# A change to a kernel

A Trainium2 kernel in Tile. Each change is traced through the code before it is run; then its result is given, and at the end why.

## The inputs

From the reference program:

~~~python
D_MODEL = 1024
BATCH = 1
SEQ = 1024
DEPTH = 1
CHUNK = 64
N_MIXERS = 2
N_SSM_LAYERS = (DEPTH + N_MIXERS - 1) // N_MIXERS
N_ATTN_LAYERS = DEPTH // N_MIXERS
SSM_EXPAND = 2
SSM_D_INNER = SSM_EXPAND * D_MODEL
SSM_HEAD_DIM = 64
SSM_HEADS = SSM_D_INNER // SSM_HEAD_DIM
SSM_GROUPS = 8
SSM_HPG = SSM_HEADS // SSM_GROUPS
SSM_STATE = 128
SSM_CONV = 4
SSM_CONV_DIM = SSM_D_INNER + 2 * SSM_GROUPS * SSM_STATE
SSM_IN_DIM = SSM_D_INNER + SSM_CONV_DIM + SSM_HEADS
DIFF_HEAD_DIM = 64
DIFF_HEADS = D_MODEL // (2 * DIFF_HEAD_DIM)
DIFF_V_DIM = 2 * DIFF_HEAD_DIM
Q_BLOCK = 128
FF_DIM = 4 * D_MODEL
DEEPNORM_ALPHA = (2 * DEPTH) ** 0.25
DEEPNORM_BETA = (8 * DEPTH) ** -0.25
EPS = 1e-5
kernel_name = "hybrid_ssd_diffattn_deepnorm_adaln"
_first_inputs = setup_inputs
_narrow_inputs = setup_inputs
~~~

The reference program's inputs, by name, type and shape:

~~~text
x: float32 [1, 1024, 1024]
c: float32 [1, 1024]
ada_w: float32 [1, 1024, 6144]
ada_b: float32 [1, 6144]
ln1_g: float32 [1, 1024]
ln1_b: float32 [1, 1024]
ln2_g: float32 [1, 1024]
ln2_b: float32 [1, 1024]
mlp_w1: float32 [1, 1024, 4096]
mlp_w2: float32 [1, 4096, 1024]
ssm_w_in: float32 [1, 1024, 6176]
ssm_conv_w: float32 [1, 4, 4096]
ssm_conv_b: float32 [1, 4096]
ssm_dt_bias: float32 [1, 32]
ssm_a_log: float32 [1, 32]
ssm_d: float32 [1, 32]
ssm_norm_w: float32 [1, 2048]
ssm_w_out: float32 [1, 2048, 1024]
attn_w_qkv: float32 [0, 1024, 3072]
attn_lq1: float32 [0, 64]
attn_lk1: float32 [0, 64]
attn_lq2: float32 [0, 64]
attn_lk2: float32 [0, 64]
attn_subln_w: float32 [0, 128]
attn_w_out: float32 [0, 1024, 1024]
~~~

## The kernel

This version passes the check below.

~~~python
import math
from contextlib import ExitStack
import concourse.bass as bass
import concourse.tile as tile
from concourse import mybir
from concourse.masks import make_identity
from concourse._compat import with_exitstack
F32 = mybir.dt.float32
F32R = mybir.dt.float32r
AF = mybir.ActivationFunctionType
ALU = mybir.AluOpType
PSUM = bass.MemoryType.PSUM
DRAM = bass.MemoryType.DRAM
P = 128
D = 1024
S = 1024
KT = D // P
NG = 8
HPG = 4
NH = 32
HD = 64
DI = 2048
FF = 4096
NF = FF // P
C = 128
NC = S // C
ALPHA = 2.0 ** 0.25
EPS = 1e-5
@with_exitstack
def trunk(ctx: ExitStack, tc: tile.TileContext, a: dict, out: bass.AP):
    nc = tc.nc
    vec, act, pool, pe, sp = nc.vector, nc.scalar, nc.gpsimd, nc.tensor, nc.sync
    dram = ctx.enter_context(tc.tile_pool(name="dram", bufs=1, space=DRAM))
    y_dram = [dram.tile([P, S], F32, name=f"y_dram{k}", tag=f"y_dram{k}") for k in range(DI // P)]
    a_dram = dram.tile([NC * NH, C], F32, name="a_dram")
    con = ctx.enter_context(tc.tile_pool(name="con", bufs=1))
    def const(shape, name, dt=F32):
        return con.tile(shape, dt, name=name, tag=name)
    phA = ExitStack()
    ca = phA.enter_context(tc.tile_pool(name="ca", bufs=1, reuse_waits="tile"))
    def consta(shape, name, dt=F32):
        return ca.tile(shape, dt, name=name, tag=name)
    c_sb = consta([P, KT], "c_sb")
    sp.dma_start(c_sb, a["c"])
    adab = consta([P, 6, KT], "adab")
    sp.dma_start(adab, a["ada_b_cols"])
    ident = const([P, P], "ident")
    make_identity(nc, ident)
    ones = consta([P, P], "ones")
    vec.memset(ones, 1.0)
    ones_r = consta([P, P], "ones_r", F32R)
    vec.tensor_copy(ones_r, ones)
    triu = consta([P, P], "triu")
    pool.affine_select(triu, ones, pattern=[[1, P]], compare_op=ALU.is_ge, fill=0.0, base=0, channel_multiplier=-1)
    trils = consta([P, P], "trils")
    pool.affine_select(trils, ones, pattern=[[-1, P]], compare_op=ALU.is_ge, fill=0.0, base=-1, channel_multiplier=1)
    ii = consta([2 * NH, NH], "ii")
    vec.tensor_copy(ii[0:NH, :], ident[0:NH, 0:NH])
    vec.tensor_copy(ii[NH:2 * NH, :], ident[NH:2 * NH, NH:2 * NH])
    eps_c = const([P, 1], "eps_c")
    vec.memset(eps_c, EPS)
    csil = consta([P, KT], "csil")
    act.activation(csil, c_sb, AF.Silu)
    mod2 = const([P, 2, KT], "mod2")
    g1b = const([P, D], "g1b")
    g2b = const([P, D], "g2b")
    ln1c = const([P, 2, KT], "ln1c")
    h2s = const([P, KT], "h2s")
    h2b = const([P, KT], "h2b")
    psm = ctx.enter_context(tc.tile_pool(name="psm", bufs=2, space=PSUM))
    mod1 = consta([P, KT, 2], "mod1")
    convw = consta([P, 32, 4], "convw")
    convb = consta([P, 32], "convb")
    dcol = consta([P, DI // P], "dcol")
    nwcol = consta([P, DI // P], "nwcol")
    dtb = consta([P, NH], "dtb")
    nega = consta([P, NH], "nega")
    dt = consta([P, NC, NH], "dt")
    acs = consta([P, NC, NH], "acs")
    wend = consta([P, NC, NH], "wend")
    dcb = consta([P, NC, NH], "dcb")
    hp = phA.enter_context(tc.tile_pool(name="hp", bufs=1, reuse_waits="tile"))
    hh = hp.tile([P, KT, S], F32R, name="hh", tag="hh")
    hl = hp.tile([P, KT, S], F32R, name="hl", tag="hl")
    wp = phA.enter_context(tc.tile_pool(name="wp", bufs=2, reuse_waits="tile"))
    queue = {}
    def load_behind(dst, src):
        with tc.issue_after(queue["head"]):
            sp.dma_start(dst, src)
    def split(src, hi, lo, e_hi, e_lo):
        if e_hi is act:
            act.copy(hi, src)
        else:
            e_hi.tensor_copy(hi, src)
        e_lo.tensor_tensor(lo, src, hi.bitcast(F32), op=ALU.subtract)
    def passes(xh, xl, wh, wl):
        return ((wh, xh), (wl, xh), (wh, xl))
    def load_w(t):
        raw = wp.tile([P, KT, P], F32, name="wraw", tag="wraw", bufs=4)
        load_behind(raw, a["w_in"][t])
        hi = wp.tile([P, KT, P], F32R, name="whi", tag="whi")
        lo = wp.tile([P, KT, P], F32R, name="wlo", tag="wlo")
        split(raw, hi, lo, act, pool)
        return hi, lo
    def proj(t):
        hi, lo = load_w(t)
        ps = psm.tile([P, 2, 512], F32, name="mm", tag="mm")
        for hf in range(2):
            ts = slice(hf * 512, hf * 512 + 512)
            for k in range(KT):
                for i, (w_, x_) in enumerate(((hi, hh), (lo, hh), (hi, hl))):
                    pe.matmul(ps[:, hf, :], lhsT=w_[:, k, :], rhs=x_[:, k, ts],
                              start=(k == 0 and i == 0), stop=(k == KT - 1 and i == 2))
        return ps
    def conv(ps, ct, dst, tmp=None):
        src = ps.rearrange("p a b -> p (a b)")
        if tmp is None:
            act.activation(dst, src, AF.Identity, scale=convw[:, ct, 3:4], bias=convb[:, ct:ct + 1])
        else:
            act.copy(tmp, src)
            src = tmp
            vec.tensor_scalar(dst, src, convw[:, ct, 3:4], convb[:, ct:ct + 1], op0=ALU.mult, op1=ALU.add)
        for j in range(1, 4):
            vec.scalar_tensor_tensor(dst[:, j:S], src[:, 0:S - j], convw[:, ct, 3 - j:4 - j], dst[:, j:S],
                                     op0=ALU.mult, op1=ALU.add)
        act.activation(dst, dst, AF.Silu)
    sbA = ExitStack()
    gp = sbA.enter_context(tc.tile_pool(name="gp", bufs=2, side="right", reuse_waits="tile"))
    hd = ExitStack()
    psh = hd.enter_context(tc.tile_pool(name="psh", bufs=1, space=PSUM))
    hdp = hd.enter_context(tc.tile_pool(name="hdp", bufs=2, reuse_waits="tile"))
    hring = gp.tile([P, 2, S], F32, name="hring", tag="zt", bufs=1)
    hps = [psm.tile([P, 2, 512], F32, name="mm", tag="mm") for _ in range(2)]
    hps.append(psh.tile([P, 2, 512], F32, name="mmh", tag="mmh"))
    for j in range(KT):
        ada = hdp.tile([P, KT, 2 * P], F32, name="ada", tag="ada", bufs=3)
        for q in range(4 if j == 0 else 1):
            n = 2 if j == 0 else KT
            sp.dma_start(ada[:, q * n:(q + 1) * n, :], a["ada_a"][j][:, q * n:(q + 1) * n, :])
        xt = hdp.tile([P, S], F32, name="xt", tag="xt", bufs=3)
        sp.dma_start(xt, a["xT"][j])
        wr = hdp.tile([P, 3 * P], F32, name="wr", tag="wr")
        queue["head"] = sp.dma_start(wr, a["w_head"][j]).ins
        if j == 0:
            sp.dma_start(convw, a["conv_w"])
            sp.dma_start(convb, a["conv_b"])
        wh = hdp.tile([P, 3 * P], F32R, name="wh", tag="wh")
        wl = hdp.tile([P, 3 * P], F32R, name="wl", tag="wl")
        split(wr, wh, wl, act, pool)
        acc = hdp.tile([P, 2, 2 * P], F32, name="macc", tag="macc")
        for k in range(KT):
            av_ = acc[:, k % 2, :]
            if k < 2:
                vec.tensor_scalar(av_, ada[:, k, :], csil[:, k:k + 1], None, op0=ALU.mult)
            else:
                vec.scalar_tensor_tensor(av_, ada[:, k, :], csil[:, k:k + 1], av_, op0=ALU.mult, op1=ALU.add)
        pm = psh.tile([P, 2], F32, name="pm", tag="pm", bufs=2)
        for i in range(2):
            for q in range(2):
                pe.matmul(pm[:, i:i + 1], lhsT=acc[:, q, i * P:(i + 1) * P], rhs=ones[:, 0:1],
                          start=(q == 0), stop=(q == 1))
        vec.tensor_scalar(mod1[:, j, 0:1], pm[:, 0:1], adab[:, 1, j:j + 1], 1.0, op0=ALU.add, op1=ALU.add)
        vec.tensor_scalar(mod1[:, j, 1:2], pm[:, 1:2], adab[:, 0, j:j + 1], None, op0=ALU.add)
        hf32 = hring[:, j % 2, :]
        act.activation(hh[:, j, :], xt, AF.Identity, scale=mod1[:, j, 0:1], bias=mod1[:, j, 1:2])
        act.activation(hf32, xt, AF.Identity, scale=mod1[:, j, 0:1], bias=mod1[:, j, 1:2])
        (vec if j % 2 == 0 else pool).tensor_tensor(hl[:, j, :], hf32, hh[:, j, :].bitcast(F32), op=ALU.subtract)
        for n in range(3):
            for hf in range(2):
                ts = slice(hf * 512, hf * 512 + 512)
                for i, (w_, x_) in enumerate(((wh, hh), (wl, hh), (wh, hl))):
                    pe.matmul(hps[n][:, hf, :], lhsT=w_[:, n * P:(n + 1) * P], rhs=x_[:, j, ts],
                              start=(j == 0 and i == 0), stop=(j == KT - 1 and i == 2))
    for dst, name in ((dcol, "d"), ):
        load_behind(dst[0:64, :], a["ssm_d"][0:1, :].partition_broadcast(64).squeeze(1))
        load_behind(dst[64:128, :], a["ssm_d"][1:2, :].partition_broadcast(64).squeeze(1))
    load_behind(nwcol, a["norm_w"])
    sp.dma_start(dtb, a["dt_bias"].partition_broadcast(P).squeeze(1))
    sp.dma_start(nega, a["a_log"].partition_broadcast(P).squeeze(1))
    load_behind(ln1c, a["ln1_cols"])
    wdr = hdp.tile([P, KT, NH], F32, name="wdr", tag="wdr", bufs=1)
    sp.dma_start(wdr, a["w_dt"])
    wd = hdp.tile([P, KT, 2 * NH], F32R, name="wd", tag="wd", bufs=1)
    split(wdr, wd[:, :, 0:NH], wd[:, :, NH:2 * NH], vec, vec)
    def new_group():
        return dict(
            B=gp.tile([P, S], F32, name="Bt", tag="Bt"),
            C=gp.tile([P, S], F32, name="Ct", tag="Ct"),
            x=gp.tile([P, 2, S], F32, name="xs", tag="xs"),
            y=[None, None],
        )
    groups = [new_group()]
    for ps, ct, dst in zip(hps, (16, 24, 0), (groups[0]["B"], groups[0]["C"], groups[0]["x"][:, 0, :])):
        conv(ps, ct, dst, hdp.tile([P, S], F32, name="ctmp", tag="ada", bufs=3))
    dtv = hdp.tile([2 * NH, S], F32, name="dtv", tag="xt", bufs=3)
    for hf in range(2):
        ts = slice(hf * 512, hf * 512 + 512)
        pd = psh.tile([2 * NH, 512], F32, name="pd", tag="pm", bufs=2)
        for k in range(KT):
            for i, x_ in enumerate((hh, hl)):
                pe.matmul(pd, lhsT=wd[:, k, :], rhs=x_[:, k, ts],
                          start=(k == 0 and i == 0), stop=(k == KT - 1 and i == 1))
        act.copy(dtv[:, ts], pd)
    pdt = psh.tile([P, NC, NH], F32, name="pdt", tag="pm", bufs=2)
    for c in range(NC):
        pe.matmul(pdt[:, c, :], lhsT=dtv[:, c * C:(c + 1) * C], rhs=ii, start=True, stop=True)
    scr = hdp.tile([P, 8, NC, NH], F32, name="scr", tag="ada", bufs=3)
    names = []
    def small(name):
        names.append(name)
        return scr[:, len(names) - 1]
    v = small("v")
    vec.tensor_tensor(v, pdt, dtb.unsqueeze(1).broadcast_to([P, NC, NH]), op=ALU.add)
    e = small("e")
    vec.scalar_tensor_tensor(e, v, -1.0, v, op0=ALU.mult, op1=ALU.max)
    act.activation(e, e, AF.Exp, scale=-1.0)
    den = small("den")
    vec.tensor_scalar(den, e, 2.0, None, op0=ALU.add)
    vec.reciprocal(den, den)
    vec.tensor_tensor(e, e, den, op=ALU.mult)
    s2 = small("s2")
    vec.tensor_tensor(s2, e, e, op=ALU.mult)
    pl = small("pl")
    vec.tensor_scalar(pl, s2, 1.0 / 15.0, None, op0=ALU.mult)
    for q in (13, 11, 9, 7, 5, 3):
        vec.scalar_tensor_tensor(pl, pl, 1.0 / q, s2, op0=ALU.add, op1=ALU.mult)
    vec.scalar_tensor_tensor(pl, pl, 1.0, e, op0=ALU.add, op1=ALU.mult)
    vec.tensor_scalar(v, v, 0.0, None, op0=ALU.max)
    vec.scalar_tensor_tensor(dt, pl, 2.0, v, op0=ALU.mult, op1=ALU.add)
    act.activation(nega, nega, AF.Exp)
    av = small("av")
    vec.scalar_tensor_tensor(av, dt, -1.0, nega.unsqueeze(1).broadcast_to([P, NC, NH]), op0=ALU.mult, op1=ALU.mult)
    avf = av.rearrange("p a b -> p (a b)")
    for lhs, dst, fn in ((triu, acs, AF.Copy), (trils, wend, AF.Exp), (ones, dcb, AF.Exp)):
        pa = psh.tile([P, NC * NH], F32, name="pa", tag="pm", bufs=2)
        pe.matmul(pa, lhsT=lhs, rhs=avf, start=True, stop=True)
        if fn == AF.Copy:
            vec.tensor_copy(dst.rearrange("p a b -> p (a b)"), pa)
        else:
            act.activation(dst.rearrange("p a b -> p (a b)"), pa, fn)
    acsf = acs.rearrange("p a b -> p (a b)")
    pat = psh.tile([P, 2, P], F32, name="pat", tag="pm", bufs=2)
    for i in range(2):
        pe.transpose(pat[:, i, :], acsf[:, i * P:(i + 1) * P], identity=ident)
    at = scr[:, 7].rearrange("p a b -> p (a b)").rearrange("p (i l) -> p i l", i=2)
    vec.tensor_copy(at, pat)
    sp.dma_start(a_dram.rearrange("(i p) l -> p i l", p=P), at)
    hd.close()
    ssp = sbA.enter_context(tc.tile_pool(name="ssp", bufs=2, reuse_waits="tile"))
    pss = sbA.enter_context(tc.tile_pool(name="pss", bufs=1, space=PSUM, reuse_waits="tile"))
    def ssd_chunk(g, c):
        G = groups[g]
        ts = slice(c * C, (c + 1) * C)
        hs = slice(g * HPG, (g + 1) * HPG)
        last = c == NC - 1
        if c % 4 == 0:
            G["y"][c // 4] = ssp.tile([P, 2, 512], F32, name="y", tag="y", bufs=3)
        yt = G["y"][c // 4]
        ar = ssp.tile([P, HPG, C], F32, name="ar", tag="ar")
        r0 = c * NH + g * HPG
        sp.dma_start(ar, a_dram[r0:r0 + HPG, :].partition_broadcast(P))
        px = pss.tile([P, 512], F32, name="px", tag="px")
        pe.transpose(px[:, 0:P], G["x"][:, 0, ts], identity=ident)
        pe.transpose(px[:, P:2 * P], G["x"][:, 1, ts], identity=ident)
        if not last:
            pe.transpose(px[:, 2 * P:3 * P], G["B"][:, ts], identity=ident)
        pe.matmul(px[:, 3 * P:4 * P], lhsT=G["B"][:, ts], rhs=G["C"][:, ts], start=True, stop=True)
        X = ssp.tile([P, HPG, HD], F32, name="X", tag="X")
        vec.tensor_tensor(X, px[:, 0:2 * P].rearrange("p (h d) -> p h d", h=HPG),
                          dt[:, c, hs].unsqueeze(2).broadcast_to([P, HPG, HD]), op=ALU.mult)
        cbm = ssp.tile([P, C], F32, name="cbm", tag="cbm")
        vec.tensor_tensor(cbm, px[:, 3 * P:4 * P], triu, op=ALU.mult)
        if not last:
            bt = ssp.tile([P, P], F32, name="bt", tag="bt")
            act.copy(bt, px[:, 2 * P:3 * P])
            xd = ssp.tile([P, HPG, HD], F32, name="xd", tag="xd")
            pool.tensor_tensor(xd, X, wend[:, c, hs].unsqueeze(2).broadcast_to([P, HPG, HD]), op=ALU.mult)
        dec = ssp.tile([P, HPG, C], F32, name="dec", tag="dec")
        for h in range(HPG):
            vec.tensor_scalar(dec[:, h, :], ar[:, h, :], acs[:, c, g * HPG + h:g * HPG + h + 1], 0.0,
                              op0=ALU.subtract, op1=ALU.min)
        act.activation(dec, dec, AF.Exp)
        vec.tensor_tensor(dec, dec, cbm.unsqueeze(1).broadcast_to([P, HPG, C]), op=ALU.mult)
        if c > 0:
            ea = ssp.tile([P, HPG, C], F32, name="ea", tag="ea")
            act.activation(ea, ar, AF.Exp)
            pool.tensor_tensor(ea, ea, G["C"][:, ts].unsqueeze(1).broadcast_to([P, HPG, C]), op=ALU.mult)
        py = pss.tile([P, 2, C], F32, name="py", tag="py")
        H = G.get("H")
        for j in range(2):
            for i in range(2):
                h = 2 * j + i
                pe.matmul(py[i * HD:(i + 1) * HD, j, :], lhsT=X[:, h, :], rhs=dec[:, h, :],
                          start=True, stop=(c == 0))
            if c > 0:
                for i in range(2):
                    h = 2 * j + i
                    pe.matmul(py[i * HD:(i + 1) * HD, j, :], lhsT=H[:, h, :], rhs=ea[:, h, :],
                              start=False, stop=True)
        for j in range(2):
            o = (c % 4) * C
            vec.scalar_tensor_tensor(yt[:, j, o:o + C], G["x"][:, j, ts], dcol[:, 2 * g + j:2 * g + j + 1],
                                     py[:, j, :], op0=ALU.mult, op1=ALU.add)
        if not last:
            pst = pss.tile([P, HPG, HD], F32, name="pst", tag="pst")
            pe.matmul(pst.rearrange("p h d -> p (h d)"), lhsT=bt, rhs=xd.rearrange("p h d -> p (h d)"),
                      start=True, stop=True)
            hn = ssp.tile([P, HPG, HD], F32, name="hn", tag="hn")
            if c == 0:
                vec.tensor_copy(hn, pst)
            else:
                vec.tensor_tensor(hn, H, dcb[:, c, hs].unsqueeze(2).broadcast_to([P, HPG, HD]), op=ALU.mult)
                vec.tensor_tensor(hn, hn, pst, op=ALU.add)
            G["H"] = hn
    def gate(g, T):
        G = groups[g]
        yt = G["y"][T]
        ts = slice(T * 512, T * 512 + 512)
        gt = yt
        pool.tensor_tensor(gt, yt, G["z"][:, :, ts], op=ALU.mult)
        s0 = ssp.tile([P, 512], F32, name="s0", tag="s0")
        s1 = ssp.tile([P, 512], F32, name="s1", tag="s1")
        act.activation(s0, gt[:, 0, :], AF.Square)
        sq = act.activation(s1, gt[:, 1, :], AF.Square)
        with tc.issue_after(sq.ins):
            act.preload_act_table_set("natural_log_exp_and_others")
        vec.tensor_tensor(s0, s0, s1, op=ALU.add)
        sh = ssp.tile([P, 512], F32R, name="sh", tag="sh")
        sl = ssp.tile([P, 512], F32R, name="sl", tag="sl")
        split(s0, sh, sl, vec, vec)
        pr = pss.tile([P, 512], F32, name="pr", tag="pr")
        pe.matmul(pr, lhsT=ones_r, rhs=sh, start=True, stop=False)
        pe.matmul(pr, lhsT=ones_r, rhs=sl, start=False, stop=True)
        m = ssp.tile([P, 512], F32, name="m", tag="s1")
        vec.tensor_scalar(m, pr, 1.0 / 256.0, EPS, op0=ALU.mult, op1=ALU.add)
        r = ssp.tile([P, 512], F32, name="r", tag="sl")
        act.activation(r, m, AF.Ln)
        act.activation(r, r, AF.Exp, scale=-0.5)
        q = ssp.tile([P, 512], F32, name="q", tag="s0")
        act.activation(q, r, AF.Square)
        vec.tensor_tensor(q, m, q, op=ALU.mult)
        vec.scalar_tensor_tensor(r, q, 3.0, r, op0=ALU.subtract, op1=ALU.mult)
        for j in range(2):
            vec.scalar_tensor_tensor(gt[:, j, :], gt[:, j, :], nwcol[:, 2 * g + j:2 * g + j + 1], r,
                                     op0=ALU.mult, op1=ALU.mult)
            sp.dma_start(y_dram[2 * g + j][:, ts], gt[:, j, :])
    def mods_block(b):
        acc = ssp.tile([P, 512], F32, name="mac", tag="mac", bufs=1)
        for kq in range(4):
            ad = ssp.tile([P, 2, 512], F32, name="adr", tag="adr", bufs=1)
            sp.dma_start(ad, a["ada_r"][b, kq])
            for i in range(2):
                k = kq * 2 + i
                if k == 0:
                    vec.tensor_scalar(acc, ad[:, 0, :], csil[:, 0:1], None, op0=ALU.mult)
                else:
                    vec.scalar_tensor_tensor(acc, ad[:, i, :], csil[:, k:k + 1], acc, op0=ALU.mult, op1=ALU.add)
        pm = pss.tile([P, 512], F32, name="pmr", tag="pr")
        if b < 4:
            for i in range(4):
                pe.matmul(pm[:, i:i + 1], lhsT=acc[:, i * P:(i + 1) * P], rhs=ones[:, 0:1], start=True, stop=True)
            w, o = b // 2, (b % 2) * 4
            vec.tensor_tensor(mod2[:, w, o:o + 4], pm[:, 0:4], adab[:, 3 + w, o:o + 4], op=ALU.add)
        else:
            pe.matmul(pm, lhsT=ones, rhs=acc, start=True, stop=True)
            dst = (g1b if b < 6 else g2b)[:, (b % 2) * 512:(b % 2) * 512 + 512]
            vec.tensor_tensor(dst, pm, dst, op=ALU.add)
    load_behind(g1b, a["ada_b_rows"][0:1, :].partition_broadcast(P).squeeze(1))
    load_behind(g2b, a["ada_b_rows"][1:2, :].partition_broadcast(P).squeeze(1))
    vec.tensor_scalar(nwcol, nwcol, -0.5, None, op0=ALU.mult)
    def emit_z(g, j):
        if j == 0:
            groups[g]["z"] = gp.tile([P, 2, S], F32, name="zt", tag="zt", bufs=1)
        ps = proj(2 * g + j)
        act.activation(groups[g]["z"][:, j, :], ps.rearrange("p a b -> p (a b)"), AF.Silu)
    work = []
    def pop(n):
        for _ in range(min(n, len(work))):
            work.pop(0)()
    debt = 0.0
    slots = []
    for g in range(NG):
        slots += [("B", g, 0), ("C", g, 0), ("x", g, 0), ("x", g, 1)]
        if g > 0:
            slots += [("z", g - 1, 0), ("z", g - 1, 1)]
    slots += [("z", NG - 1, 0), ("z", NG - 1, 1)]
    slots = slots[3:]
    for n, (kind, g, j) in enumerate(slots):
        if kind == "B":
            groups.append(new_group())
        if kind == "z":
            emit_z(g, j)
            if j == 1:
                work += [lambda g=g: gate(g, 0), lambda g=g: gate(g, 1)]
        else:
            base = {"B": 32 + g, "C": 40 + g, "x": 16 + 2 * g + j}[kind]
            ps = proj(base)
            conv(ps, base - 16, groups[g]["x"][:, j, :] if kind == "x" else groups[g][kind])
            if kind == "x" and j == 1:
                work += [lambda g=g, c=c: ssd_chunk(g, c) for c in range(NC)]
        if n % 5 == 0 and n // 5 < 8:
            mods_block(n // 5)
        debt += 2.0 if g == NG - 1 else 10.0 / 6.0
        pop(int(debt))
        debt -= int(debt)
    pop(len(work))
    sbA_close = sbA.close
    sbA_close()
    phA.close()
    ps2 = ctx.enter_context(tc.tile_pool(name="ps2", bufs=2, space=PSUM, reuse_waits="tile"))
    per = ctx.enter_context(tc.tile_pool(name="per", bufs=1, side="right", reuse_waits="tile"))
    h2h = per.tile([P, KT, S], F32R, name="h2h", tag="h2h")
    h2l = per.tile([P, KT, S], F32R, name="h2l", tag="h2l")
    res = per.tile([P, NC, D], F32, name="res", tag="res")
    def rstd_of(pl_, var, n, nm):
        m = pl_.tile([P, n], F32, name="rm" + nm, tag="rm" + nm)
        vec.tensor_scalar(m, var, EPS, None, op0=ALU.add)
        r = pl_.tile([P, n], F32, name="rr" + nm, tag="rr" + nm)
        act.activation(r, m, AF.Ln)
        act.activation(r, r, AF.Exp, scale=-0.5)
        q = pl_.tile([P, n], F32, name="rq" + nm, tag="rq" + nm)
        vec.tensor_tensor(q, r, r, op=ALU.mult)
        vec.tensor_tensor(q, q, m, op=ALU.mult)
        vec.tensor_scalar(q, q, -0.5, 1.5, op0=ALU.mult, op1=ALU.add)
        vec.tensor_tensor(r, r, q, op=ALU.mult)
        return r
    def stats(pl_, src, mv, nm):
        st = pl_.tile([P, 2, 6], F32, name="st" + nm, tag="st" + nm)
        for i in range(2):
            vec.bn_stats(st[:, i, :], src[:, i * 512:(i + 1) * 512])
        vec.bn_aggr(mv, st.rearrange("p a b -> p (a b)"))
    lnp = ctx.enter_context(tc.tile_pool(name="lnp", bufs=1, reuse_waits="tile"))
    lg = lnp.tile([P, D], F32, name="lg", tag="lg")
    lbb = lnp.tile([P, D], F32, name="lbb", tag="lbb")
    ob = ExitStack()
    ob_pool = ob.enter_context(tc.tile_pool(name="ob", bufs=2, side="right", reuse_waits="tile"))
    yp0 = ExitStack()
    yp0_pool = yp0.enter_context(tc.tile_pool(name="yp0", bufs=1, reuse_waits="tile"))
    vec.scalar_tensor_tensor(h2s, mod2[:, 1, :], 1.0, ln1c[:, 0, :], op0=ALU.add, op1=ALU.mult)
    vec.scalar_tensor_tensor(h2b, mod2[:, 1, :], 1.0, ln1c[:, 1, :], op0=ALU.add, op1=ALU.mult)
    vec.tensor_tensor(h2b, h2b, mod2[:, 0, :], op=ALU.add)
    def ln1(T, sts):
        mv = lnp.tile([P, 4, 2], F32, name="mv", tag="mv")
        for t in range(4):
            vec.bn_aggr(mv[:, t, :], sts[t].rearrange("p a b -> p (a b)"))
        r = rstd_of(lnp, mv[:, :, 1], 4, "1")
        for t in range(4):
            row = res[:, T * 4 + t, :]
            vec.tensor_scalar(row, row, mv[:, t, 0:1], r[:, t:t + 1], op0=ALU.subtract, op1=ALU.mult)
        ts = slice(T * 512, T * 512 + 512)
        for k in range(KT):
            if k % 2 == 0:
                pt = ps2.tile([P, 2, 512], F32, name="mm2", tag="mm2")
            for t in range(4):
                pe.transpose(pt[:, k % 2, t * P:(t + 1) * P], res[:, T * 4 + t, k * P:(k + 1) * P], identity=ident)
            h2 = lnp.tile([P, 512], F32, name="h2", tag="h2", bufs=2)
            act.activation(h2, pt[:, k % 2, :], AF.Identity, scale=h2s[:, k:k + 1], bias=h2b[:, k:k + 1])
            split(h2, h2h[:, k, ts], h2l[:, k, ts], vec, vec if k % 2 == 0 else pool)
    def residual(T):
        for t in range(4):
            row = res[:, T * 4 + t, :]
            vec.tensor_tensor(row, row, lg, op=ALU.mult)
            vec.tensor_tensor(row, row, lbb, op=ALU.add)
    KL = 2
    def y_tiles(T, k, yp):
        if T == 1 and k < KT:
            return h2h[:, k, 512:1024], h2l[:, k, 512:1024]
        return [yp.tile([P, 512], F32R, name=f"y{i}_{k}", tag=f"y{i}_{k}") for i in range(2)]
    def out_pass(T, Dh, yt, yp, sts):
        ds_ = slice(Dh * 512, Dh * 512 + 512)
        po = [psm.tile([P, 2, 512], F32, name="mm", tag="mm") if Dh == 0 else
              ps2.tile([P, 2, 512], F32, name="mm2", tag="mm2") for _ in range(2)]
        ws = []
        for k in range(16):
            wr = ob_pool.tile([P, 512], F32, name="owr", tag="owr", bufs=3)
            sp.dma_start(wr, a["w_out"][k][:, ds_])
            wh = ob_pool.tile([P, 512], F32R, name="owh", tag="owh", bufs=3)
            wl = ob_pool.tile([P, 512], F32R, name="owl", tag="owl", bufs=3)
            split(wr, wh, wl, act, pool)
            ws.append((wh, wl))
            if Dh == 0:
                yr = ob_pool.tile([P, 512], F32, name="yr", tag="yr")
                sp.dma_start(yr, y_dram[k][:, T * 512:T * 512 + 512])
                yt.append(y_tiles(T, k, yp))
                split(yr, yt[k][0], yt[k][1], act, vec)
            ks = [k] if k < 16 - KL else range(16 - KL, 16) if k == 15 else []
            for t in range(4):
                sl = slice(t * P, (t + 1) * P)
                for k_ in ks:
                    (wh_, wl_), (yh_, yl_) = ws[k_], yt[k_]
                    for i, (l_, r_) in enumerate(((yh_, wh_), (yh_, wl_), (yl_, wh_))):
                        pe.matmul(po[t // 2][:, t % 2, :], lhsT=l_[:, sl], rhs=r_,
                                  start=(k_ == 0 and i == 0), stop=(k_ == 15 and i == 2))
            if Dh == 0 and k % 4 == 0:
                t = T * 4 + k // 4
                sp.dma_start(res[:, t, :], a["x"][t])
        for t in range(4):
            tm = ob_pool.tile([P, 512], F32, name="tm", tag="tm", bufs=2)
            vec.tensor_tensor(tm, po[t // 2][:, t % 2, :], g1b[:, ds_], op=ALU.mult)
            row = res[:, T * 4 + t, ds_]
            vec.scalar_tensor_tensor(row, row, ALPHA, tm, op0=ALU.mult, op1=ALU.add)
            if Dh == 0:
                sts.append(lnp.tile([P, 2, 6], F32, name="st1", tag="st1", bufs=8))
            vec.bn_stats(sts[t][:, Dh, :], row)
    yt, sts = [], []
    out_pass(0, 0, yt, yp0_pool, sts)
    sp.dma_start(lg, a["ln_rows"][0:1, :].partition_broadcast(P).squeeze(1))
    sp.dma_start(lbb, a["ln_rows"][1:2, :].partition_broadcast(P).squeeze(1))
    vec.tensor_scalar(lg, lg, ALPHA, None, op0=ALU.mult)
    vec.tensor_scalar(lbb, lbb, ALPHA, None, op0=ALU.mult)
    out_pass(0, 1, yt, yp0_pool, sts)
    yp0.close()
    mpa = ctx.enter_context(tc.tile_pool(name="mpa", bufs=2, reuse_waits="tile"))
    def load1(f):
        w1r = mpa.tile([P, KT, P], F32, name="w1r", tag="w1r")
        sp.dma_start(w1r, a["w1"][f])
        wh = mpa.tile([P, KT, P], F32R, name="w1h", tag="w1h")
        wl = mpa.tile([P, KT, P], F32R, name="w1l", tag="w1l")
        split(w1r, wh, wl, act, pool)
        return wh, wl
    ln1(0, sts)
    residual(0)
    with tc.tile_pool(name="yp1", bufs=1, reuse_waits="tile") as yp1:
        yt, sts = [], []
        out_pass(1, 0, yt, yp1, sts)
        w1s = [load1(0), load1(1)]
        out_pass(1, 1, yt, yp1, sts)
    ob.close()
    mp = ctx.enter_context(tc.tile_pool(name="mp", bufs=2, reuse_waits="tile"))
    u = {}
    w2 = {}
    def load2(f, eng=vec):
        w2r = mp.tile([P, D], F32, name="w2r", tag="w2r")
        sp.dma_start(w2r, a["w2"][f])
        eng.tensor_tensor(w2r, w2r, g2b, op=ALU.mult)
        if f < NF - 1:
            w2h = mp.tile([P, D], F32R, name="w2h", tag="w2h", bufs=3)
            w2l = mp.tile([P, D], F32R, name="w2l", tag="w2l", bufs=3)
        else:
            w2h = mpa.tile([P, D], F32R, name="w1h", tag="w1h")
            w2l = mpa.tile([P, D], F32R, name="w1l", tag="w1l")
        split(w2r, w2h, w2l, act, pool)
        w2[f] = (w2h, w2l)
    def up(f, w1, halves):
        wh, wl = w1
        n = len(halves)
        ps = psm.tile([P, 2, 512], F32, name="mm", tag="mm")
        for hf in halves:
            ts = slice(hf * 512, hf * 512 + 512)
            for k in range(KT):
                for i, (w_, x_) in enumerate(((wh, h2h), (wl, h2h), (wh, h2l))):
                    pe.matmul(ps[:, hf, :], lhsT=w_[:, k, :], rhs=x_[:, k, ts],
                              start=(k == 0 and i == 0), stop=(k == KT - 1 and i == 2))
        if halves[0] == 0:
            pl_, tg = (mp, ("uh", "ul")) if f < NF - 1 else (mpa, ("w1h", "w1l"))
            u[f] = [pl_.tile([P, S], F32R, name=t_, tag=t_, bufs=3 if f < NF - 1 else 2) for t_ in tg]
        r = mp.tile([P, S], F32, name="r", tag="r")
        cs = slice(halves[0] * 512, halves[-1] * 512 + 512)
        act.activation(r[:, cs], ps[:, halves[0]:halves[-1] + 1, :].rearrange("p a b -> p (a b)"), AF.Relu)
        vec.tensor_tensor(r[:, cs], r[:, cs], r[:, cs], op=ALU.mult)
        split(r[:, cs], u[f][0][:, cs], u[f][1][:, cs], act, vec)
    def down(fs, toks, final=False):
        for t in toks:
            sl = slice(t * P, (t + 1) * P)
            po = ps2.tile([P, 2, 512], F32, name="mm2", tag="mm2")
            for n, f in enumerate(fs):
                (uh, ul), (w2h, w2l) = u[f], w2[f]
                for Dh in range(2):
                    ds_ = slice(Dh * 512, Dh * 512 + 512)
                    for i, (l_, r_) in enumerate(((uh, w2h), (uh, w2l), (ul, w2h))):
                        pe.matmul(po[:, Dh, :], lhsT=l_[:, sl], rhs=r_[:, ds_],
                                  start=(n == 0 and i == 0), stop=(n == len(fs) - 1 and i == 2))
            row = res[:, t, :]
            vec.tensor_tensor(row, row, po.rearrange("p a b -> p (a b)"), op=ALU.add)
            if final:
                mv = mp.tile([P, 2], F32, name="mv2", tag="mv2")
                stats(mp, row, mv, "2")
                r = rstd_of(mp, mv[:, 1:2], 1, "2")
                if t % 2 == 0 and t < NC - 2:
                    mr = mp.tile([P, 1], F32, name="mr", tag="mr")
                    vec.scalar_tensor_tensor(mr, mv[:, 0:1], -1.0, r, op0=ALU.mult, op1=ALU.mult)
                    act.activation(row, row, AF.Identity, scale=r, bias=mr)
                    pool.tensor_tensor(row, row, lg, op=ALU.mult)
                    pool.tensor_tensor(row, row, lbb, op=ALU.add)
                else:
                    vec.scalar_tensor_tensor(row, row, mv[:, 0:1], lg, op0=ALU.subtract, op1=ALU.mult)
                    vec.scalar_tensor_tensor(row, row, r, lbb, op0=ALU.mult, op1=ALU.add)
                sp.dma_start(out[t], row)
    def load(f):
        w = load1(f)
        load2(f)
        return w
    both, lo4, hi4 = (0, 1), range(4), range(4, 8)
    ln1(1, sts)
    load2(0, pool)
    load2(1, pool)
    up(0, w1s[0], (0,))
    up(1, w1s[1], (0,))
    down((0, 1), lo4)
    up(0, w1s[0], (1,))
    up(1, w1s[1], (1,))
    residual(1)
    sp.dma_start(lg, a["ln_rows"][2:3, :].partition_broadcast(P).squeeze(1))
    sp.dma_start(lbb, a["ln_rows"][3:4, :].partition_broadcast(P).squeeze(1))
    up(2, load(2), both)
    down((0, 1), hi4)
    for f in range(3, NF):
        up(f, load(f), both)
        if f % 2 == 0 and f < NF - 2:
            down((f - 2, f - 1), range(NC))
    down((NF - 4, NF - 3, NF - 2, NF - 1), range(NC), final=True)
def kernel(**inputs):
    import numpy as np
    import concourse.bacc as _bacc
    import concourse.tile as _tile
    from concourse import mybir as _mybir
    from concourse.bass_utils import run_bass_kernel_spmd as _run
    g = {k: np.asarray(v) for k, v in inputs.items()}
    x = g["x"][0]
    ada_w, ada_b = g["ada_w"][0], g["ada_b"][0].reshape(6, D)
    aw = ada_w.reshape(KT, P, 6, D)
    ada_a = aw[:, :, [1, 0], :].reshape(KT, P, 2, KT, P).transpose(3, 1, 0, 2, 4).reshape(KT, P, KT, 2 * P)
    ada_r = aw[:, :, [3, 4, 2, 5], :].reshape(4, 2, P, 8, 512).transpose(3, 0, 2, 1, 4)
    w_in = g["ssm_w_in"][0]
    wt = w_in[:, :6144].reshape(KT, P, 48, P).transpose(2, 1, 0, 3)
    arrays = {
        "xT": x.T.reshape(KT, P, S),
        "x": x.reshape(NC, P, D),
        "c": g["c"][0].reshape(KT, P).T,
        "ada_a": ada_a,
        "ada_r": ada_r,
        "ada_b_cols": ada_b.reshape(6, KT, P).transpose(2, 0, 1),
        "ada_b_rows": ada_b[[2, 5]],
        "w_in": wt,
        "w_head": wt[[32, 40, 16]].transpose(2, 1, 0, 3).reshape(KT, P, 3 * P),
        "w_dt": w_in[:, 6144:].reshape(KT, P, NH).transpose(1, 0, 2),
        "conv_w": g["ssm_conv_w"][0].reshape(4, 32, P).transpose(2, 1, 0),
        "conv_b": g["ssm_conv_b"][0].reshape(32, P).T,
        "ssm_d": g["ssm_d"][0].reshape(16, 2).T,
        "norm_w": g["ssm_norm_w"][0].reshape(16, P).T,
        "dt_bias": g["ssm_dt_bias"][0].reshape(1, NH),
        "a_log": g["ssm_a_log"][0].reshape(1, NH),
        "w_out": g["ssm_w_out"][0].reshape(16, P, D),
        "ln1_cols": np.stack([g["ln1_g"][0], g["ln1_b"][0]]).reshape(2, KT, P).transpose(2, 0, 1),
        "ln_rows": np.stack([g["ln1_g"][0], g["ln1_b"][0], g["ln2_g"][0], g["ln2_b"][0]]),
        "w1": g["mlp_w1"][0].reshape(KT, P, NF, P).transpose(2, 1, 0, 3),
        "w2": g["mlp_w2"][0].reshape(NF, P, D),
    }
    nc = _bacc.Bacc("TRN2", target_bir_lowering=False, num_devices=1)
    feeds, aps = {}, {}
    for name, arr in arrays.items():
        arr = np.ascontiguousarray(arr)
        feeds[f"in_{name}_dram"] = arr
        aps[name] = nc.dram_tensor(f"in_{name}_dram", arr.shape, _mybir.dt.from_np(arr.dtype), kind="ExternalInput").ap()
    out = nc.dram_tensor("out_0_dram", (NC, P, D), F32, kind="ExternalOutput").ap()
    with _tile.TileContext(nc, schedule_with_timeline_sim=True) as tc:
        trunk(tc, aps, out)
    r = _run(nc, [feeds], core_ids=[0])
    return r.results[0]["out_0_dram"].reshape(1, S, D)
~~~

## The check

Each version is built for the chip and then run in the instruction-level simulator with its race detector on. The run must end, and the outputs must be finite and agree with the reference within bounds. A version can fail by a data race, a semaphore race, a deadlock, NaN or inf, wrong values, a read of memory that it has not written, or a refusal by the build. The simulator fills memory that was never written with NaN and refuses most reads of bytes that still belong to an earlier tile. Tile gives a tile its slot at its first write; tiles of one tag take their slots in the order in which the code first writes them, while other ready work may be reordered; a deadlock over slots is found when the kernel is built.

## Change 1, to the kernel above

~~~diff
--- before.py
+++ after.py
@@ -41,9 +41,9 @@
     def consta(shape, name, dt=F32):
         return ca.tile(shape, dt, name=name, tag=name)
     c_sb = consta([P, KT], "c_sb")
-    sp.dma_start(c_sb, a["c"])
+    act.dma_start(c_sb, a["c"])
     adab = consta([P, 6, KT], "adab")
-    sp.dma_start(adab, a["ada_b_cols"])
+    act.dma_start(adab, a["ada_b_cols"])
     ident = const([P, P], "ident")
     make_identity(nc, ident)
     ones = consta([P, P], "ones")
@@ -54,9 +54,11 @@
     pool.affine_select(triu, ones, pattern=[[1, P]], compare_op=ALU.is_ge, fill=0.0, base=0, channel_multiplier=-1)
     trils = consta([P, P], "trils")
     pool.affine_select(trils, ones, pattern=[[-1, P]], compare_op=ALU.is_ge, fill=0.0, base=-1, channel_multiplier=1)
-    ii = consta([2 * NH, NH], "ii")
-    vec.tensor_copy(ii[0:NH, :], ident[0:NH, 0:NH])
-    vec.tensor_copy(ii[NH:2 * NH, :], ident[NH:2 * NH, NH:2 * NH])
+    ii = consta([P, 2, NH], "ii")
+    vec.memset(ii, 0.0)
+    for i in range(4):
+        rows = slice(i * NH, (i + 1) * NH)
+        vec.tensor_copy(ii[rows, i // 2, :], ident[rows, rows])
     eps_c = const([P, 1], "eps_c")
     vec.memset(eps_c, EPS)
     csil = consta([P, KT], "csil")
@@ -84,15 +86,16 @@
     hl = hp.tile([P, KT, S], F32R, name="hl", tag="hl")
     wp = phA.enter_context(tc.tile_pool(name="wp", bufs=2, reuse_waits="tile"))
     queue = {}
-    def load_behind(dst, src):
-        with tc.issue_after(queue["head"]):
+    def load_behind(dst, src, what="head"):
+        with tc.issue_after(queue[what]):
             sp.dma_start(dst, src)
+    def high(src, hi, eng):
+        return (act.copy if eng is act else eng.tensor_copy)(hi, src)
+    def low(src, hi, lo, eng):
+        eng.tensor_tensor(lo, src, hi.bitcast(F32), op=ALU.subtract)
     def split(src, hi, lo, e_hi, e_lo):
-        if e_hi is act:
-            act.copy(hi, src)
-        else:
-            e_hi.tensor_copy(hi, src)
-        e_lo.tensor_tensor(lo, src, hi.bitcast(F32), op=ALU.subtract)
+        high(src, hi, e_hi)
+        low(src, hi, lo, e_lo)
     def passes(xh, xl, wh, wl):
         return ((wh, xh), (wl, xh), (wh, xl))
     def load_w(t):
@@ -132,7 +135,8 @@
     hring = gp.tile([P, 2, S], F32, name="hring", tag="zt", bufs=1)
     hps = [psm.tile([P, 2, 512], F32, name="mm", tag="mm") for _ in range(2)]
     hps.append(psh.tile([P, 2, 512], F32, name="mmh", tag="mmh"))
-    for j in range(KT):
+    pd = psh.tile([4 * NH, 512], F32, name="pd", tag="pd")
+    def head_mod(j):
         ada = hdp.tile([P, KT, 2 * P], F32, name="ada", tag="ada", bufs=3)
         for q in range(4 if j == 0 else 1):
             n = 2 if j == 0 else KT
@@ -141,9 +145,19 @@
         sp.dma_start(xt, a["xT"][j])
         wr = hdp.tile([P, 3 * P], F32, name="wr", tag="wr")
         queue["head"] = sp.dma_start(wr, a["w_head"][j]).ins
-        if j == 0:
+        if j == 2:
             sp.dma_start(convw, a["conv_w"])
             sp.dma_start(convb, a["conv_b"])
+        if j == 0:
+            wdr = gp.tile([P, KT, NH], F32, name="wdr", tag="Bt")
+            sp.dma_start(wdr, a["w_dt"])
+            wd = hdp.tile([P, KT, 6 * NH], F32R, name="wd", tag="wd", bufs=1)
+            zeros = consta([P, 2 * NH], "zeros")
+            vec.memset(zeros, 0.0)
+            for q in (0, 4):
+                vec.tensor_copy(wd[:, :, q * NH:(q + 2) * NH], zeros.unsqueeze(1).broadcast_to([P, KT, 2 * NH]))
+            split(wdr, wd[:, :, 2 * NH:3 * NH], wd[:, :, 3 * NH:4 * NH], vec, vec)
+            queue["wd"] = wd
         wh = hdp.tile([P, 3 * P], F32R, name="wh", tag="wh")
         wl = hdp.tile([P, 3 * P], F32R, name="wl", tag="wl")
         split(wr, wh, wl, act, pool)
@@ -154,23 +168,39 @@
                 vec.tensor_scalar(av_, ada[:, k, :], csil[:, k:k + 1], None, op0=ALU.mult)
             else:
                 vec.scalar_tensor_tensor(av_, ada[:, k, :], csil[:, k:k + 1], av_, op0=ALU.mult, op1=ALU.add)
-        pm = psh.tile([P, 2], F32, name="pm", tag="pm", bufs=2)
+        pm = psh.tile([P, 2], F32, name="pm", tag="pm")
         for i in range(2):
             for q in range(2):
-                pe.matmul(pm[:, i:i + 1], lhsT=acc[:, q, i * P:(i + 1) * P], rhs=ones[:, 0:1],
-                          start=(q == 0), stop=(q == 1))
+                mm_ = pe.matmul(pm[:, i:i + 1], lhsT=acc[:, q, i * P:(i + 1) * P], rhs=ones[:, 0:1],
+                                start=(q == 0), stop=(q == 1))
+        queue["pm"] = mm_.ins
         vec.tensor_scalar(mod1[:, j, 0:1], pm[:, 0:1], adab[:, 1, j:j + 1], 1.0, op0=ALU.add, op1=ALU.add)
         vec.tensor_scalar(mod1[:, j, 1:2], pm[:, 1:2], adab[:, 0, j:j + 1], None, op0=ALU.add)
         hf32 = hring[:, j % 2, :]
         act.activation(hh[:, j, :], xt, AF.Identity, scale=mod1[:, j, 0:1], bias=mod1[:, j, 1:2])
         act.activation(hf32, xt, AF.Identity, scale=mod1[:, j, 0:1], bias=mod1[:, j, 1:2])
-        (vec if j % 2 == 0 else pool).tensor_tensor(hl[:, j, :], hf32, hh[:, j, :].bitcast(F32), op=ALU.subtract)
+        (vec if j % 2 == 0 or j == KT - 1 else pool).tensor_tensor(hl[:, j, :], hf32, hh[:, j, :].bitcast(F32), op=ALU.subtract)
+        return wh, wl
+    def head_mm(j, w, lo):
+        wh, wl = w
+        wd = queue["wd"]
         for n in range(3):
             for hf in range(2):
                 ts = slice(hf * 512, hf * 512 + 512)
-                for i, (w_, x_) in enumerate(((wh, hh), (wl, hh), (wh, hl))):
+                for w_, x_ in (((wh, hl), ) if lo else ((wh, hh), (wl, hh))):
                     pe.matmul(hps[n][:, hf, :], lhsT=w_[:, n * P:(n + 1) * P], rhs=x_[:, j, ts],
-                              start=(j == 0 and i == 0), stop=(j == KT - 1 and i == 2))
+                              start=(j == 0 and w_ is wh and not lo), stop=(j == KT - 1 and lo))
+        for hf in range(2):
+            pe.matmul(pd, lhsT=wd[:, j, (2 - 2 * hf) * NH:(6 - 2 * hf) * NH],
+                      rhs=(hl if lo else hh)[:, j, hf * 512:hf * 512 + 512],
+                      start=(j == 0 and not lo and hf == 0), stop=(j == KT - 1 and lo and hf == 1))
+    w = head_mod(0)
+    for j in range(KT):
+        head_mm(j, w, False)
+        nxt = head_mod(j + 1) if j + 1 < KT else None
+        with tc.issue_after(queue["pm"]):
+            head_mm(j, w, True)
+        w = nxt
     for dst, name in ((dcol, "d"), ):
         load_behind(dst[0:64, :], a["ssm_d"][0:1, :].partition_broadcast(64).squeeze(1))
         load_behind(dst[64:128, :], a["ssm_d"][1:2, :].partition_broadcast(64).squeeze(1))
@@ -178,10 +208,6 @@
     sp.dma_start(dtb, a["dt_bias"].partition_broadcast(P).squeeze(1))
     sp.dma_start(nega, a["a_log"].partition_broadcast(P).squeeze(1))
     load_behind(ln1c, a["ln1_cols"])
-    wdr = hdp.tile([P, KT, NH], F32, name="wdr", tag="wdr", bufs=1)
-    sp.dma_start(wdr, a["w_dt"])
-    wd = hdp.tile([P, KT, 2 * NH], F32R, name="wd", tag="wd", bufs=1)
-    split(wdr, wd[:, :, 0:NH], wd[:, :, NH:2 * NH], vec, vec)
     def new_group():
         return dict(
             B=gp.tile([P, S], F32, name="Bt", tag="Bt"),
@@ -192,18 +218,11 @@
     groups = [new_group()]
     for ps, ct, dst in zip(hps, (16, 24, 0), (groups[0]["B"], groups[0]["C"], groups[0]["x"][:, 0, :])):
         conv(ps, ct, dst, hdp.tile([P, S], F32, name="ctmp", tag="ada", bufs=3))
-    dtv = hdp.tile([2 * NH, S], F32, name="dtv", tag="xt", bufs=3)
-    for hf in range(2):
-        ts = slice(hf * 512, hf * 512 + 512)
-        pd = psh.tile([2 * NH, 512], F32, name="pd", tag="pm", bufs=2)
-        for k in range(KT):
-            for i, x_ in enumerate((hh, hl)):
-                pe.matmul(pd, lhsT=wd[:, k, :], rhs=x_[:, k, ts],
-                          start=(k == 0 and i == 0), stop=(k == KT - 1 and i == 1))
-        act.copy(dtv[:, ts], pd)
-    pdt = psh.tile([P, NC, NH], F32, name="pdt", tag="pm", bufs=2)
+    dtv = hdp.tile([4 * NH, 512], F32, name="dtv", tag="xt", bufs=3)
+    act.copy(dtv, pd)
+    pdt = psh.tile([P, NC, NH], F32, name="pdt", tag="pm")
     for c in range(NC):
-        pe.matmul(pdt[:, c, :], lhsT=dtv[:, c * C:(c + 1) * C], rhs=ii, start=True, stop=True)
+        pe.matmul(pdt[:, c, :], lhsT=dtv[:, (c % 4) * C:(c % 4 + 1) * C], rhs=ii[:, c // 4, :], start=True, stop=True)
     scr = hdp.tile([P, 8, NC, NH], F32, name="scr", tag="ada", bufs=3)
     names = []
     def small(name):
@@ -232,14 +251,14 @@
     vec.scalar_tensor_tensor(av, dt, -1.0, nega.unsqueeze(1).broadcast_to([P, NC, NH]), op0=ALU.mult, op1=ALU.mult)
     avf = av.rearrange("p a b -> p (a b)")
     for lhs, dst, fn in ((triu, acs, AF.Copy), (trils, wend, AF.Exp), (ones, dcb, AF.Exp)):
-        pa = psh.tile([P, NC * NH], F32, name="pa", tag="pm", bufs=2)
+        pa = psh.tile([P, NC * NH], F32, name="pa", tag="pm")
         pe.matmul(pa, lhsT=lhs, rhs=avf, start=True, stop=True)
         if fn == AF.Copy:
             vec.tensor_copy(dst.rearrange("p a b -> p (a b)"), pa)
         else:
             act.activation(dst.rearrange("p a b -> p (a b)"), pa, fn)
     acsf = acs.rearrange("p a b -> p (a b)")
-    pat = psh.tile([P, 2, P], F32, name="pat", tag="pm", bufs=2)
+    pat = psh.tile([P, 2, P], F32, name="pat", tag="pm")
     for i in range(2):
         pe.transpose(pat[:, i, :], acsf[:, i * P:(i + 1) * P], identity=ident)
     at = scr[:, 7].rearrange("p a b -> p (a b)").rearrange("p (i l) -> p i l", i=2)
@@ -274,7 +293,7 @@
             bt = ssp.tile([P, P], F32, name="bt", tag="bt")
             act.copy(bt, px[:, 2 * P:3 * P])
             xd = ssp.tile([P, HPG, HD], F32, name="xd", tag="xd")
-            pool.tensor_tensor(xd, X, wend[:, c, hs].unsqueeze(2).broadcast_to([P, HPG, HD]), op=ALU.mult)
+            vec.tensor_tensor(xd, X, wend[:, c, hs].unsqueeze(2).broadcast_to([P, HPG, HD]), op=ALU.mult)
         dec = ssp.tile([P, HPG, C], F32, name="dec", tag="dec")
         for h in range(HPG):
             vec.tensor_scalar(dec[:, h, :], ar[:, h, :], acs[:, c, g * HPG + h:g * HPG + h + 1], 0.0,
@@ -455,7 +474,8 @@
                 pe.transpose(pt[:, k % 2, t * P:(t + 1) * P], res[:, T * 4 + t, k * P:(k + 1) * P], identity=ident)
             h2 = lnp.tile([P, 512], F32, name="h2", tag="h2", bufs=2)
             act.activation(h2, pt[:, k % 2, :], AF.Identity, scale=h2s[:, k:k + 1], bias=h2b[:, k:k + 1])
-            split(h2, h2h[:, k, ts], h2l[:, k, ts], vec, vec if k % 2 == 0 else pool)
+            queue["h2"] = high(h2, h2h[:, k, ts], vec).ins
+            low(h2, h2h[:, k, ts], h2l[:, k, ts], vec if k % 2 == 0 else pool)
     def residual(T):
         for t in range(4):
             row = res[:, T * 4 + t, :]
@@ -473,16 +493,27 @@
         ws = []
         for k in range(16):
             wr = ob_pool.tile([P, 512], F32, name="owr", tag="owr", bufs=3)
-            sp.dma_start(wr, a["w_out"][k][:, ds_])
-            wh = ob_pool.tile([P, 512], F32R, name="owh", tag="owh", bufs=3)
-            wl = ob_pool.tile([P, 512], F32R, name="owl", tag="owl", bufs=3)
-            split(wr, wh, wl, act, pool)
-            ws.append((wh, wl))
+            queue["w"] = sp.dma_start(wr, a["w_out"][k][:, ds_]).ins
             if Dh == 0:
                 yr = ob_pool.tile([P, 512], F32, name="yr", tag="yr")
                 sp.dma_start(yr, y_dram[k][:, T * 512:T * 512 + 512])
+            wh = ob_pool.tile([P, 512], F32R, name="owh", tag="owh", bufs=3)
+            wl = ob_pool.tile([P, 512], F32R, name="owl", tag="owl", bufs=3)
+            hi_eng = vec if T == 0 and Dh == 0 and k < 3 else act
+            if T == 1 and Dh == 1:
+                vec.tensor_tensor(wr, wr, g1b[:, ds_], op=ALU.mult)
+            high(wr, wh, hi_eng)
+            if Dh == 0:
                 yt.append(y_tiles(T, k, yp))
-                split(yr, yt[k][0], yt[k][1], act, vec)
+                first = high(yr, yt[k][0], hi_eng)
+            if hi_eng is vec:
+                with tc.issue_after(first.ins):
+                    low(wr, wh, wl, vec)
+            else:
+                low(wr, wh, wl, pool)
+            if Dh == 0:
+                low(yr, yt[k][0], yt[k][1], vec)
+            ws.append((wh, wl))
             ks = [k] if k < 16 - KL else range(16 - KL, 16) if k == 15 else []
             for t in range(4):
                 sl = slice(t * P, (t + 1) * P)
@@ -493,10 +524,12 @@
                                   start=(k_ == 0 and i == 0), stop=(k_ == 15 and i == 2))
             if Dh == 0 and k % 4 == 0:
                 t = T * 4 + k // 4
-                sp.dma_start(res[:, t, :], a["x"][t])
+                load_behind(res[:, t, :], a["x"][t], "w")
         for t in range(4):
-            tm = ob_pool.tile([P, 512], F32, name="tm", tag="tm", bufs=2)
-            vec.tensor_tensor(tm, po[t // 2][:, t % 2, :], g1b[:, ds_], op=ALU.mult)
+            tm = po[t // 2][:, t % 2, :]
+            if not (T == 1 and Dh == 1):
+                tm = ob_pool.tile([P, 512], F32, name="tm", tag="tm", bufs=2)
+                vec.tensor_tensor(tm, po[t // 2][:, t % 2, :], g1b[:, ds_], op=ALU.mult)
             row = res[:, T * 4 + t, ds_]
             vec.scalar_tensor_tensor(row, row, ALPHA, tm, op0=ALU.mult, op1=ALU.add)
             if Dh == 0:
@@ -504,11 +537,11 @@
             vec.bn_stats(sts[t][:, Dh, :], row)
     yt, sts = [], []
     out_pass(0, 0, yt, yp0_pool, sts)
-    sp.dma_start(lg, a["ln_rows"][0:1, :].partition_broadcast(P).squeeze(1))
-    sp.dma_start(lbb, a["ln_rows"][1:2, :].partition_broadcast(P).squeeze(1))
+    out_pass(0, 1, yt, yp0_pool, sts)
+    load_behind(lg, a["ln_rows"][0:1, :].partition_broadcast(P).squeeze(1), "w")
+    load_behind(lbb, a["ln_rows"][1:2, :].partition_broadcast(P).squeeze(1), "w")
     vec.tensor_scalar(lg, lg, ALPHA, None, op0=ALU.mult)
     vec.tensor_scalar(lbb, lbb, ALPHA, None, op0=ALU.mult)
-    out_pass(0, 1, yt, yp0_pool, sts)
     yp0.close()
     mpa = ctx.enter_context(tc.tile_pool(name="mpa", bufs=2, reuse_waits="tile"))
     def load1(f):
@@ -557,8 +590,12 @@
         r = mp.tile([P, S], F32, name="r", tag="r")
         cs = slice(halves[0] * 512, halves[-1] * 512 + 512)
         act.activation(r[:, cs], ps[:, halves[0]:halves[-1] + 1, :].rearrange("p a b -> p (a b)"), AF.Relu)
-        vec.tensor_tensor(r[:, cs], r[:, cs], r[:, cs], op=ALU.mult)
-        split(r[:, cs], u[f][0][:, cs], u[f][1][:, cs], act, vec)
+        early = halves == (0,)
+        if early:
+            act.activation(r[:, cs], r[:, cs], AF.Square)
+        else:
+            vec.tensor_tensor(r[:, cs], r[:, cs], r[:, cs], op=ALU.mult)
+        split(r[:, cs], u[f][0][:, cs], u[f][1][:, cs], act, pool if early else vec)
     def down(fs, toks, final=False):
         for t in toks:
             sl = slice(t * P, (t + 1) * P)
~~~

### Trace

1. Hunks in order:
   - `c_sb` and `adab` loads move to the act queue.
   - `ii` becomes [128, 2, 32].
   - `split` is divided into `high` and `low`; `load_behind` takes a key.
   - New PSUM tile `pd` [128, 512]; tag `pm` drops to one buffer.
   - The head loop becomes `head_mod`/`head_mm`, with `wdr` in tag `Bt` of `gp`, `wd` [P, 8, 192], and a new const `zeros`. `convw`/`convb` loads move to j == 2, and the last `hl` subtract goes to vec.
   - `dtv` becomes [128, 512], and the `pdt` matmuls change their indices.
   - `xd` moves to vec.
   - `ln1` uses high/low.
   - `out_pass` reorders the splits, scales `wr` by `g1b` for T = 1, Dh = 1, and queues the `res` loads after `queue["w"]`.
   - `lg`/`lbb` loads move after the second pass.
   - `up` uses act Square and a pool subtract for `halves == (0,)`.

2. PSUM banks in the head. `psm` holds tag mm, 2 bufs × 2 banks = 4. `psh` holds mmh 2, `pd` 2 KiB = 1, and `pm` 1 = 4. The sum is 8 of 8. Each pm-tag tile is at most one bank (`pa` is 256 fp32, `pdt` 8×32×4 = 1 KiB), so it fits exactly.

3. SBUF in the head is close, so bytes per partition, with small tiles padded to 32:
   - con: 512+32+64+4096+4096+64+32+32 = 8928.
   - ca: c_sb 32, adab 192, four 512 squares 2048, ii 256, csil 32, mod1 64, convw 512, convb 128, dcol+nwcol 128, dtb+nega 256, four 1024 = 4096, zeros 256: 8000.
   - hp 65536; wp 16384+8192+8192 = 32768; gp 8192+8192+8192+16384 = 40960.
   - hdp: ada 24576, xt 12288, wr/wh/wl 9216, macc 4096, wd 8×192×4 = 6144: 56320.

   The total is 212512. The Trainium skill's SBUF page gives about 208 KiB usable after the DMA scratch, which is 212992 bytes. The margin is a few hundred bytes.

4. Is that enough, given that "about" is not exact? The first `out_pass` of the unchanged layout gives a comparison: con 8928, per 98304, lnp 4096+4096+32+96+512+4096 = 12928, ob 18432+4096+4096 = 26624, yp0 32×2048 = 65536. That is 212320, which the earlier version already builds with. The head now needs 192 bytes more than that proven peak and stays below the nominal limit. The later ssp phase is 156192+55296 = 211488, which is smaller. A small risk remains, no overflow.

5. `wd` contents. q = 0 zeroes columns 0–63, q = 4 zeroes 128–191, and the split fills 64–95 with hi and 96–127 with lo. All 192 columns are written before `head_mm(0)`. For hf = 0 the slice is 64:192, so output rows are hi, lo, 0, 0. For hf = 1 it is 0:128, rows 0, 0, hi, lo. So `pd` rows 0–63 carry tokens 0–511 and rows 64–127 tokens 512–1023.

6. Does the accumulation into one `pd` bank keep its bits? Start is true only at j = 0, not lo, hf = 0, covering all 128 partitions and 512 columns. Every later matmul writes the same region without it, so it adds (zeros to the other half). The PSUM page says a first matmul clears only its own bank; `pm` and `hps` lie in others. Stop comes at j = 7, lo, hf = 1, the last. For `hps`, each (n, hf) bank starts once with `w_ is wh and not lo` at j = 0 and then gets wl·hh and wh·hl. The sums are the same three products as before.

7. `ii` and `pdt`: i = 0, 1 put identity blocks in rows 0–63 of plane 0; i = 2, 3 put them in rows 64–127 of plane 1; the memset fills the rest. Chunk c = 5 takes dtv columns 128:256 and plane 1, so rows 64–95 plus 96–127, hi + lo of tokens 640–767. Correct. `dtv` is fully written by one act.copy of `pd`.

8. Can `issue_after(queue["pm"])` close a cycle? Code order is hi(0), mod(1), lo(0), hi(1), mod(2), lo(1). lo(0) follows pm(1), which needs ada(1), the macc slot and the pm slot freed by the mod1 reads of j = 0; none needs lo(0). wh(2) needs wh(0) released, hence lo(0), hence pm(1): backwards only. At j = 7, `queue["pm"]` is still pm(7), already issued before hi(7). hring half j%2 is reused at j+2 only after its hl subtract. xt has 3 slots. The order is acyclic.

9. `wdr` takes a `Bt` slot first, group 0's B the second, group 1's B the first after the `wd` split has read it. That split waits only on the DMA. Group 1's B is written whole by the conv's activation over S columns, so no old bytes are read. `convw` loads at j = 2 still precede the convs traced after the loop, and Tile tracks the read.

10. `out_pass`, T = 0, k = 0: wr, yr loaded, high(wr) on vec, high(yr) on vec as `first`, then low(wr) behind `first`. `first` needs the yr DMA, whose slot is freed by low(yr k−2). k = 3 goes to act/pool, and `hi_eng` is defined on every path. With Dh = 1, hi_eng is act, so `first` is not touched. ks is empty at 14 and covers 14 and 15 at the end; three owh slots suffice.

11. T = 1, Dh = 1: `wr` is multiplied by `g1b[:, ds_]` in place before both high and low; g1b varies along the output column and is equal in all partitions, so po already holds the product. Then `scalar_tensor_tensor(row, row, ALPHA, tm…)` has one SBUF and one PSUM input, within the VectorE rule of one PSUM tensor. The `sts` use stays the same.

12. `load_behind(res…, "w")` follows the current w_out DMA on the same sp queue; that DMA waits on owr slots, never on res before the epilogue. lg/lbb now load after pass (0,1), still before `residual(0)`, and their ALPHA scaling follows the loads.

13. `up`: Square on act in place, then pool subtracts SBUF tiles only. `(0,) == (0,)` matches; `both` and `(1,)` stay on vec. `xd` on vec reads X and wend, both SBUF at partition 0. `queue["h2"]` is never used; harmless.

14. No failing place appears. The riskiest new access is the shared `pd` accumulation, closed by the single `start=(j == 0 and not lo and hf == 0)` over all partitions; after it comes the SBUF total of 212512 against about 208 KiB. The forecast is that the version passes.

Verdict before the run: it passes the check (chance of passing: 83 in 100).

### Result

The version passed the check.

## Why change 1 passed

A near version failed with a data race:

~~~text
PsumBankConflict: PSUM bank conflict (core 0): PE WRITE(pdt_602) and the earlier PE WRITE(pdt_602) both use PSUM bank 7, partitions 0-31, and nothing orders them: the earlier instruction is PE instruction #224 and engine PE is only synchronized with PE instructions through #208. PSUM collision: two Tensor Engine matmuls from different row tiles (stationary operands at SBUF partitions 0 and 64, tiling mode 64x128) write the same PSUM bank quadrant (partitions 0-127 and 0-127) without ordering. The PE array runs different row tiles of one tiling mode concurrently; on trn2 this is NRT error 1004 (PSUM_COLLISION) at 4 or more fp32 columns per matmul and silently wrong sums at 1-2 columns.
[cut]
~~~

From that version to this one:

~~~diff
--- before.py
+++ after.py
@@ -55,7 +55,9 @@
     trils = consta([P, P], "trils")
     pool.affine_select(trils, ones, pattern=[[-1, P]], compare_op=ALU.is_ge, fill=0.0, base=-1, channel_multiplier=1)
-    ii = consta([P, NH], "ii")
+    ii = consta([P, 2, NH], "ii")
+    vec.memset(ii, 0.0)
     for i in range(4):
-        vec.tensor_copy(ii[i * NH:(i + 1) * NH, :], ident[i * NH:(i + 1) * NH, i * NH:(i + 1) * NH])
+        rows = slice(i * NH, (i + 1) * NH)
+        vec.tensor_copy(ii[rows, i // 2, :], ident[rows, rows])
     eps_c = const([P, 1], "eps_c")
     vec.memset(eps_c, EPS)
@@ -152,7 +154,7 @@
             wd = hdp.tile([P, KT, 6 * NH], F32R, name="wd", tag="wd", bufs=1)
             zeros = consta([P, 2 * NH], "zeros")
-            pool.memset(zeros, 0.0)
+            vec.memset(zeros, 0.0)
             for q in (0, 4):
-                pool.tensor_copy(wd[:, :, q * NH:(q + 2) * NH], zeros.unsqueeze(1).broadcast_to([P, KT, 2 * NH]))
+                vec.tensor_copy(wd[:, :, q * NH:(q + 2) * NH], zeros.unsqueeze(1).broadcast_to([P, KT, 2 * NH]))
             split(wdr, wd[:, :, 2 * NH:3 * NH], wd[:, :, 3 * NH:4 * NH], vec, vec)
             queue["wd"] = wd
@@ -221,6 +223,5 @@
     pdt = psh.tile([P, NC, NH], F32, name="pdt", tag="pm")
     for c in range(NC):
-        rows = slice(c // 4 * 2 * NH, (c // 4 + 1) * 2 * NH)
-        pe.matmul(pdt[:, c, :], lhsT=dtv[rows, (c % 4) * C:(c % 4 + 1) * C], rhs=ii[rows, :], start=True, stop=True)
+        pe.matmul(pdt[:, c, :], lhsT=dtv[:, (c % 4) * C:(c % 4 + 1) * C], rhs=ii[:, c // 4, :], start=True, stop=True)
     scr = hdp.tile([P, 8, NC, NH], F32, name="scr", tag="ada", bufs=3)
     names = []
~~~

The place that could most easily have broken is the `pdt` loop, where eight matmuls write 32-column slices of one PSUM bank. With tokens 512–1023 in rows 64–127 of `dtv`, the natural form takes only those rows as the stationary operand.

The near version did that with `lhsT=dtv[rows, ...]`. Chunks 0–3 start at partition 0 and chunks 4–7 at partition 64, which are two row tiles writing one bank. Its message names exactly this: "stationary operands at SBUF partitions 0 and 64, tiling mode 64x128", with nothing ordering the writes to `pdt_602`. The pair is likely one of chunks 0–3 against one of 4–7.

The passing line uses `lhsT=dtv[:, ...]` with `rhs=ii[:, c // 4, :]`. All 128 rows contract, so there is one row tile, and queue order is enough. `vec.memset(ii, 0.0)` and the two planes zero the unwanted half, so the sum stays hi + lo of the right chunk.

The deciding rule stands in the message and in the Trainium skill's PSUM page: different row tiles may not access one PSUM bank at the same time. The move of the `zeros` and `wd` fills from pool to vec has no visible part in the race.

The trace in hindsight. The forecast was right. Step 7 came nearest to the deciding place: it recounted the `pdt` rows and planes correctly, but asked only whether the values come out right. It never asked why all 128 rows are contracted, so the row-tile risk was passed over, and step 14 named the `pd` accumulation as the riskiest access instead. The result settles step 4's doubt: 212512 bytes fit. It also bears out the acyclic order in step 8 and the single start flag in step 6, in the simulator; a chip was not run.

To carry over. When a change packs two halves of a matmul operand into different partition ranges, check the start partition and row count of every stationary slice that writes one PSUM bank. Contracting all 128 rows against a zero-padded operand keeps a single row tile.
